# A change to a kernel

A Trainium2 kernel in raw Bass. Each change is traced through the code before it is run; then its result is given, and at the end why.

## The inputs

From the reference program:

~~~python
D_MODEL = 1024
BATCH = 1
SEQ = 512
DEPTH = 2
DEC_BATCH = 1
DEC_SEQ = 32
PAST_LEN = 128
CHUNK = 64
N_PAIRS = DEPTH // 2
EPS = 1e-6
NEG_INF = -1e30
ROPE_THETA = 500000.0
HEAD_DIM = 64
ROT_DIM = HEAD_DIM // 4
Q_BLOCK = 128
POOL_WINDOWS = (2, 4, 8, 16)
POOL_GROUP = D_MODEL // 8
D_A = len(POOL_WINDOWS) * POOL_GROUP
POOL_STATE = max(POOL_WINDOWS) - 1
H_B = D_MODEL // 128
HKV_B = 2
GQA_B = H_B // HKV_B
WINDOW = 128
WIN_CHUNKS = WINDOW // CHUNK
D_B = H_B * HEAD_DIM
D_EVEN_IN = D_A + D_B + 2 * HKV_B * HEAD_DIM
H_C = 4
DK_C = 64
DV_C = 128
GATE_RANK = 16
GATE_NORM = 16.0
D_CQK = H_C * DK_C
D_C = H_C * DV_C
H_D = 4
HD_D = 64
D_D = H_D * 2 * HD_D
D_ODD_IN = 2 * D_CQK + 2 * D_C + GATE_RANK + 3 * D_D
D_FF = 2816
CONV_W = 3
kernel_name = 'hybrid_streaming_encoder_step'
_drawn_inputs = setup_inputs
def setup_inputs(seed: int = 0) -> dict:
    key = jax.random.key(seed)
    ks = iter(list(jax.random.split(key, 32)))
    def nrm(shape, scale):
        return scale * jax.random.normal(next(ks), shape, jnp.float32)
    def gain(shape):
        return 1.0 + 0.05 * jax.random.normal(next(ks), shape, jnp.float32)
    swa_rows = min(WINDOW, PAST_LEN)
    return {
        'x_prompt': nrm((BATCH, SEQ, D_MODEL), 1.0),
        'x_sample': nrm((DEC_BATCH, DEC_SEQ, D_MODEL), 1.0),
        'cache_pool': nrm((N_PAIRS, DEC_BATCH, POOL_STATE, D_A), 1.0),
        'cache_swa_k': nrm((N_PAIRS, DEC_BATCH, swa_rows, HKV_B, HEAD_DIM), 1.0),
        'cache_swa_v': nrm((N_PAIRS, DEC_BATCH, swa_rows, HKV_B, HEAD_DIM), 1.0),
        'state_gla': nrm((N_PAIRS, DEC_BATCH, H_C, DK_C, DV_C), 0.5),
        'cache_diff_k': nrm((N_PAIRS, DEC_BATCH, PAST_LEN, H_D, 2, HD_D), 1.0),
        'cache_diff_v': nrm((N_PAIRS, DEC_BATCH, PAST_LEN, H_D, 2 * HD_D), 1.0),
        'cache_ffn_conv': nrm((DEPTH, DEC_BATCH, CONV_W - 1, D_FF), 1.0),
        'norm_mix_w': gain((DEPTH, D_MODEL)),
        'norm_ffn_w': gain((DEPTH, D_MODEL)),
        'final_norm_w': gain((D_MODEL,)),
        'even_w_in': nrm((N_PAIRS, D_MODEL, D_EVEN_IN), D_MODEL ** -0.5),
        'pool_w': nrm((N_PAIRS, len(POOL_WINDOWS), POOL_GROUP, POOL_GROUP), POOL_GROUP ** -0.5),
        'pool_scale': gain((N_PAIRS, D_A)),
        'swa_sinks': nrm((N_PAIRS, H_B), 1.0),
        'even_w_out': nrm((N_PAIRS, D_A + D_B, D_MODEL), (D_A + D_B) ** -0.5),
        'odd_w_in': nrm((N_PAIRS, D_MODEL, D_ODD_IN), D_MODEL ** -0.5),
        'gla_w_gate2': nrm((N_PAIRS, GATE_RANK, D_CQK), GATE_RANK ** -0.5),
        'gla_b_gate': nrm((N_PAIRS, D_CQK), 0.1),
        'gla_norm_w': gain((N_PAIRS, DV_C)),
        'diff_lambda': nrm((N_PAIRS, 4, HD_D), 0.1),
        'diff_norm_w': gain((N_PAIRS, 2 * HD_D)),
        'odd_w_out': nrm((N_PAIRS, D_C + D_D, D_MODEL), (D_C + D_D) ** -0.5),
        'ffn_w_up': nrm((DEPTH, D_MODEL, 2 * D_FF), D_MODEL ** -0.5),
        'ffn_conv_w': nrm((DEPTH, CONV_W, D_FF), 0.5),
        'ffn_conv_b': nrm((DEPTH, D_FF), 0.02),
        'ffn_w_down': nrm((DEPTH, D_FF, D_MODEL), D_FF ** -0.5),
    }
def setup_inputs(seed=0):
    import zlib
    import numpy as np
    out = dict(_drawn_inputs(seed))
    spreads = {}
    factors = {'swa_sinks': 8.0, 'gla_norm_w': 3.62, 'diff_norm_w': 3.914, 'ffn_conv_b': 3.719}
    for name, (base, spread) in spreads.items():
        noise = np.random.default_rng([zlib.crc32(name.encode()), seed]).standard_normal(out[name].shape)
        drawn = base * np.exp(spread * noise) if base else spread * noise
        out[name] = jnp.asarray(drawn.astype(out[name].dtype))
    for name, factor in factors.items():
        out[name] = (out[name] * factor).astype(out[name].dtype)
    return out
~~~

## The kernel

This version passes the check below. Parts that the changes do not touch are left out, as marked.

~~~python
import math
from contextlib import ExitStack
import concourse.bass as bass
import numpy as np
from concourse import mybir
F32 = mybir.dt.float32
F32R = mybir.dt.float32r
BF16 = mybir.dt.bfloat16
ALU = mybir.AluOpType
ACT = mybir.ActivationFunctionType
AX = mybir.AxisListType
P = 128
D, SEQ, SMP, PAST = 1024, 512, 32, 128
T = SEQ + SMP
HALF = T // 2
KC = D // P
FF = 2816
FC = FF // P
CHUNK = 64
EPS = 1e-6
NEG = -1e30
LAMBDA_INIT = 0.8 - 0.6 * math.exp(-0.3 * 1)
POOL_W = (2, 4, 8, 16)
PS = 15
UE = PS + SEQ + PS + SMP
GE = 2 + SEQ + 2 + SMP
CO = SEQ + 2 + SMP
KEYS = SEQ + PAST + SMP
THETA, ROT = 500000.0, 16
EVEN_IN, ODD_IN, OUT, UP, DOWN_PARTS = 10, 25, 8, 2 * FC, 3
DOWN = KC * DOWN_PARTS
S_EVEN_OUT = EVEN_IN
S_UP = [EVEN_IN + OUT, 0]
S_DOWN = [S_UP[0] + UP, 0]
S_ODD_IN = S_DOWN[0] + DOWN
S_ODD_OUT = S_ODD_IN + ODD_IN
S_UP[1] = S_ODD_OUT + OUT
S_DOWN[1] = S_UP[1] + UP
NSLAB = S_DOWN[1] + DOWN
RING, RAW = 4, 2
COLS = {}
# ... lines 42 to 47 left out
NCONST = _at
ODD_CHUNKS = (["cr"] + ["cq"] * 2 + ["ck"] * 2 + ["cv"] * 4 + ["dv"] * 4 + ["cg"] * 4 + ["dk"] * 4 + ["dq"] * 4)
EVEN_CHUNKS = ["u"] * 4 + ["v", "k"] + ["q"] * 4
V_KW0, V_ALL = 9, 11
T_STATES = [2, 4, 6, 8, 9]
X_ODD = 3 * KC
NEVEN, NODD, NOUT = 5, 4, 23
PARTNER = [(k + 8) % 16 if k < 16 else k for k in range(32)]
GLA_SLOT0 = 14
TILES = [(t * P, P if t < 4 else SMP) for t in range(5)]
def build(nc, io):
    ctx = ExitStack()
    with ctx:
        base = 16512
        top = [base]
        def at(name, shape, dt, offset):
            return nc.alloc_sbuf_tensor_at(name, shape, dt, offset=offset)
        def sb(name, shape, dt=F32):
            size = int(np.prod(shape[1:])) * (2 if dt == BF16 else 4)
            size = (size + 31) // 32 * 32
            t = at(name, shape, dt, top[0])
            top[0] += size
            return t
# ... lines 71 to 99 left out
        def const(name, *shape):
            a, b = COLS[name]
            v = consts[:, a:b]
            if len(shape) == 2:
                v = v.rearrange("p (a b) -> p a b", a=shape[0])
            if len(shape) == 3:
                v = v.rearrange("p (a b c) -> p a b c", a=shape[0], b=shape[1])
            return v
# ... lines 108 to 111 left out
        def region(prefix, start, end):
            here = [start]
            def take(name, shape):
                t = at(prefix + name, shape, F32, here[0])
                here[0] += (int(np.prod(shape[1:])) * 4 + 31) // 32 * 32
                assert here[0] <= end, name
                return t
            return take
# ... lines 120 to 161 left out
        psum = ctx.enter_context(nc.psum_tensor("psum", [P, 8, 512], F32))
        def pair(k):
            return psum[:, 2 * k:2 * k + 2, 0:HALF]
        def pieces(k):
            return [(psum[:, 2 * k, 0:HALF], 0, HALF),
                    (psum[:, 2 * k + 1, 0:SEQ - HALF], HALF, SEQ - HALF),
                    (psum[:, 2 * k + 1, SEQ - HALF:HALF], SEQ, SMP)]
        def halves(v):
            return v.rearrange("p (h t) -> p h t", h=2)
        def sem(name):
            return ctx.enter_context(nc.semaphore(name))
# ... lines 173 to 205 left out
        EU = [(b, g) for b in range(5) for g in range(2)]
        OU = [(b, h) for b in range(5) for h in range(4)]
        def even_block(b):
            if b == 4:
                return (SEQ, SMP), (SEQ, PAST + SMP), [("cache", P), (4, SMP)]
            lo = max(b - 1, 0)
            return (b * P, P), (lo * P, (b + 1 - lo) * P), [(t, P) for t in range(lo, b + 1)]
        def odd_block(b):
            if b == 4:
                return (SEQ, SMP), (SEQ, PAST + SMP), [("cache", P), (4, SMP)]
            return (b * P, P), (0, (b + 1) * P), [(t, P) for t in range(b + 1)]
        def s_even(u):
            b = u % 2
            return psum[:, 2 * b:2 * b + 2, :].rearrange("p c (h k) -> p (c h) k", h=2)
        class Order:
            def __init__(self, eng, own):
                self.eng, self.own, self.n = eng, own, {}
                self.last = None
            def __call__(self, ins, sem_=None):
                s = self.own if sem_ is None else sem_
                ins.then_inc(s, 1)
                self.n[s.name] = self.n.get(s.name, 0) + 1
                self.last = (s, self.n[s.name])
                return self.n[s.name]
            def wait(self):
                self.eng.wait_ge(*self.last)
        def settle(eng):
            eng.wait_ge(in_const, 16)
# ... lines 234 to 237 left out
            def load(s, r):
                sp.dma_start(w_raw[:, r], io["weights"][s]).then_inc(in_w[r], 16)
# ... lines 240 to 258 left out
            def split(i, k, first=False):
                s = RING * i + k
                pool.wait_ge(in_w[k % RAW], (RING // RAW) * 16 * i + 16 * (k // RAW + 1))
                if not first:
                    pool.wait_ge(ticks, 1)
                    pool.wait_ge(slab_done, s - RING + 1)
                    pool.tensor_tensor(tick[:, :], tick[:, :], tick[:, :], ALU.mult).then_inc(ticks, 1)
                pool.tensor_scalar(w_hi[:, k], w_raw[:, k % RAW], 1.0, 0.0, ALU.mult, ALU.add).then_inc(w_hi_done, 1)
                pool.wait_ge(w_hi_done, s + 1)
                pool.tensor_tensor(w_lo[:, k], w_raw[:, k % RAW], w_hi[:, k].bitcast(F32),
                                   ALU.subtract).then_inc(w_ready, 1)
# ... lines 270 to 277 left out
        def _(pe):
            def tiles(acc, s, pairs, first, last):
                for n, (kt, xh, xl) in enumerate(pairs):
                    wh = w_hi[:, s % RING, kt * P:(kt + 1) * P]
                    wl = w_lo[:, s % RING, kt * P:(kt + 1) * P]
                    for half in range(2):
                        cols = slice(half * HALF, (half + 1) * HALF)
                        out = psum[:, 2 * acc + half, 0:HALF]
                        pe.matmul(out, wh, xh[:, cols], start=first and n == 0, stop=False)
                        pe.matmul(out, wh, xl[:, cols], start=False, stop=False)
                        ins = pe.matmul(out, wl, xh[:, cols], start=False, stop=last and n == len(pairs) - 1)
                return ins
            def h_tiles(c0, c1):
                return [(c, h_hi[:, c], h_lo[:, c]) for c in range(c0, c1)]
            def total(n, acc):
                pe.wait_ge(sum_add, KC * (n + 1))
                for half in range(2):
                    ins = pe.matmul(psum[:, 2 * acc + half, 0:HALF], ones, sumsq[:, half * HALF:(half + 1) * HALF],
                                    start=True, stop=True)
                ins.then_inc(sum_ready, 1)
            def in_projection(n_norm, s0, ev0, chunks, side):
                for n in range(chunks):
                    pe.wait_ge(w_ready, s0 + n + 1)
                    if n >= 2:
                        pe.wait_ge(evac, ev0 + n - 1)
                    for c in range(KC):
                        if n == 0:
                            pe.wait_ge(h_ready, KC * n_norm + c + 1)
                        ins = tiles(2 + n % 2, s0 + n, h_tiles(c, c + 1), c == 0, c == KC - 1)
                    ins.then_inc(slab_done, 1)
                    side(n)
            def out_chunk(s, m, acc, yh, yl, c0):
                pe.wait_ge(w_ready, s + 1)
                part = [(4 * (m % 2) + c, yh[:, c0 + c], yl[:, c0 + c]) for c in range(4)]
                tiles(acc, s, part, True, True).then_inc(slab_done if m % 2 else mid_done, 1)
            def ffn(layer, n_norm, upd0):
                s0, d0, f0 = S_UP[layer], S_DOWN[layer], FC * layer
                def up(i, k, fresh=False):
                    pe.wait_ge(w_ready, RING * i + (s0 + k + 1))
                    if not fresh:
                        pe.wait_ge(y_f if k % 2 else gate_out, 2 * i + (f0 + k // 2 - 1))
                    tiles(k, s0 + k, h_tiles(0, KC), True, True).then_inc(slab_done, 1)
# ... lines 320 to 373 left out
            def even_scores(u):
                b, g = EU[u]
                (q0, nq), (k0, nk), _ = even_block(b)
                if u < 2:
# ... lines 378 to 382 left out
                S = s_even(u)
# ... lines 384 to 393 left out
            even_scores(1)
            for u, (b, g) in enumerate(EU):
                (q0, nq), _, runs = even_block(b)
                pe.wait_ge(p_norm, u + 1)
# ... lines 398 to 412 left out
                for kb, (t, kn) in enumerate(runs):
                    v = e_vc[0:kn, 64 * g:64 * g + 64] if t == "cache" else e_v[0:kn, t, 64 * g:64 * g + 64]
                    ins = pe.matmul(psum[64 * g:64 * g + 64, 4, 0:4 * nq], v, probsT[u % 2][0:kn, kb, 0:4 * nq],
                                    start=kb == 0, stop=kb == len(runs) - 1)
                ins.then_inc(o_ready, 1)
                if u + 2 < len(EU):
                    even_scores(u + 2)
            pe.wait_ge(y_lo_done, 9)
# ... lines 421 to 427 left out
            def turn(n, src, waits):
                for s, v in waits:
                    pe.wait_ge(s, v)
                for t, (c, w) in enumerate(TILES):
                    ins = pe.transpose(psum[0:w, t // 4, (t % 4) * P:(t % 4 + 1) * P], src[:, c:c + w], ident)
                ins.then_inc(turned, 1)
# ... lines 434 to 514 left out
            def odd_scores(u):
                b, h = OU[u]
                (q0, nq), (k0, nk), _ = odd_block(b)
                if u < 2:
# ... lines 519 to 523 left out
                for c in range(2):
                    rows = slice(64 * c, 64 * c + 64)
                    S = psum[0:nq, 2 * (u % 2) + c, 0:nk]
# ... lines 527 to 533 left out
            odd_scores(1)
            for u, (b, h) in enumerate(OU):
                (q0, nq), _, runs = odd_block(b)
                pe.wait_ge(p_norm, 10 + u + 1)
# ... lines 538 to 551 left out
                for kb, (t, kn) in enumerate(runs):
                    v = d_vc[0:kn, h * P:(h + 1) * P] if t == "cache" else o_dv[0:kn, t, h * P:(h + 1) * P]
                    ins = pe.matmul(psum[:, 4, h * nq:(h + 1) * nq], v, probsT[u % 2][0:kn, 0, kb * nq:(kb + 1) * nq],
                                    start=kb == 0, stop=kb == len(runs) - 1)
                ins.then_inc(o_ready, 1)
                if u + 2 < len(OU):
                    odd_scores(u + 2)
                if h == 3:
# ... lines 560 to 571 left out
        def _(ac):
            o = Order(ac, act)
            loop = [None]
            def square(c, n, i=None):
                if i is not None:
                    settle(ac)
                o(ac.activation(sq[:, c % 2], x[:, c] if i is None else x[:, 4 * i + c], ACT.Square), sq_ready)
            def norm(n, acc):
                ac.wait_ge(sum_ready, n + 1)
                o(ac.activation(halves(rstd), pair(acc), ACT.Sqrt, bias=eps, scale=1.0 / D), rms_ready)
                if n < 4:
                    for c in range(KC):
                        ac.wait_ge(h_f, KC * n + c + 1)
                        o(ac.activation(h_hi[:, c], sq[:, c % 2], ACT.Copy), h_hi_done)
            def group_copy(dst, acc, gap):
                for n, (src, c, w) in enumerate(pieces(acc)):
                    at_ = c + gap + (gap if c >= SEQ else 0)
                    ins = ac.activation(dst[:, at_:at_ + w], src, ACT.Copy)
                return ins
            def dma(dst, src, s):
                ac.dma_start(dst, src).then_inc(s, 16)
# ... lines 593 to 619 left out
            def out_squares(n, upd0):
                for m in range(KC):
                    ac.wait_ge(x_upd, upd0 + m + 1)
                    ac.wait_ge(sum_add, KC * n + m - 1)
                    square(m, n)
            dma(consts[:, :], io["consts"], in_const)
            dma(e_wpool[:, :, :], io["pool_w"], in_even)
            dma(e_vc[:, :], io["swa_v"], in_even)
            dma(e_rope[:, :, :], io["rope"], in_even)
            dma(e_kT[:, SEQ:SEQ + PAST], io["swa_k"], in_even)
            dma(e_u[:, :, PS + SEQ:2 * PS + SEQ], io["pool_past"], in_even)
            ac.wait_ge(in_x, 16)
            for c in range(KC):
                if c >= 2:
                    ac.wait_ge(sum_add, c - 1)
                square(c, 0)
            ac.wait_ge(in_const, 16)
            norm(0, 0)
            for n, kind in enumerate(EVEN_CHUNKS):
                ac.wait_ge(slab_done, n + 1)
                acc = 2 + n % 2
                if kind == "u":
                    group_copy(e_u[:, n], acc, PS).then_inc(evac, 1)
                elif kind == "v":
                    ac.activation(halves(e_vT[:, :]), pair(acc), ACT.Copy).then_inc(evac, 1)
                else:
                    if n >= 7:
                        ac.wait_ge(rope_done, n - 6)
                    ac.activation(halves(ez[:, n % 2]), pair(acc), ACT.Copy).then_inc(evac, 1)
                if n == 5:
                    ac.wait_ge(turned, 1)
                    ac.activation(e_v[:, 0:4], psum[:, 0, :].rearrange("p (t f) -> p t f", t=4), ACT.Copy)
                    ac.activation(e_v[0:SMP, 4], psum[0:SMP, 1, 0:P], ACT.Copy).then_inc(v_out, 1)
                if n >= 6:
                    g = n - 6
                    ac.wait_ge(side_mm, g + 1)
                    ac.activation(halves(y_hi[:, g]), pair((g + 1) % 2), ACT.Copy,
                                  scale=const("pool_scale")[:, g:g + 1]).then_inc(y_hi_done, 1)
            dma(io["pool_new"][:, :, 0], e_u[:, :, SEQ:SEQ + PS], out_done)
            dma(io["pool_new"][:, :, 1], e_u[:, :, UE - PS:UE], out_done)
            ac.wait_ge(v_out, 1)
            dma(io["swa_v_new"][0], e_v[:, 3], out_done)
            dma(io["swa_v_new"][1, 0:P - SMP], e_vc[SMP:P, :], out_done)
            dma(io["swa_v_new"][1, P - SMP:P], e_v[0:SMP, 4], out_done)
            ac.wait_ge(rope_done, 1)
            dma(io["swa_k_new"][:, 0], e_kT[:, SEQ - P:SEQ], out_done)
            dma(io["swa_k_new"][:, 1], e_kT[:, KEYS - P:KEYS], out_done)
            def even_exp(u):
                b, g = EU[u]
                (_, nq), (_, nk), _ = even_block(b)
                sm = small[0:nq, u % 2]
                ac.wait_ge(negm, u + 1)
                if u >= 2:
                    ac.wait_ge(p_turned, u - 1)
                S = s_even(u)
                for j in range(4):
                    o(ac.activation(probs[u % 2][0:nq, j * 256:j * 256 + nk], S[0:nq, j, 0:nk], ACT.Exp,
                                    bias=sm[:, 4 + j:5 + j], scale=0.125, accum_out=sm[:, 8 + j:9 + j]))
                ac.activation(sm[:, 16:20], sm[:, 12:16], ACT.Exp).then_inc(e_ready, 1)
            even_exp(0)
            for u, (b, g) in enumerate(EU):
                (q0, nq), _, runs = even_block(b)
                if u + 1 < len(EU):
                    even_exp(u + 1)
                ac.wait_ge(p_turned, u + 1)
                if u >= 2:
                    ac.wait_ge(o_ready, u - 1)
                for kb, (_, kn) in enumerate(runs):
                    ins = ac.activation(probsT[u % 2][0:kn, kb, 0:4 * nq], psum[0:kn, 2 * (u % 2) + kb, 0:4 * nq],
                                        ACT.Copy)
                ins.then_inc(pT_out, 1)
                if g == 1:
                    ac.wait_ge(o_ready, u + 1)
                    ac.activation(h_hi[:, 4:8, q0:q0 + nq], psum[:, 4, 0:4 * nq].rearrange("p (j q) -> p j q", j=4),
                                  ACT.Copy).then_inc(y_hi_done, 1)
            out_squares(1, KC)
            norm(1, 0)
            ac.wait_ge(out_done, 16 * 7)
            ffn(0, 1, 2 * KC)
            ac.wait_ge(x_upd, 3 * KC)
            dma(o_wg[0:16, :], io["gate_w"], in_odd)
            dma(o_rope[:, :, :], io["rope"], in_odd)
            dma(o_lp[:, :], io["lambda"], in_odd)
            dma(o_s_in[:, :], io["state"], in_odd)
            dma(io["tails"][:, 0], tails[:, :, :], out_done)
            norm(2, 2)
            for n, kind in enumerate(ODD_CHUNKS):
                ac.wait_ge(slab_done, S_ODD_IN + n + 1)
                acc = 2 + n % 2
                src = pair(acc)
                if kind == "cr":
                    ac.activation(halves(o_cr[0:16, :]), src[0:16], ACT.Copy).then_inc(evac, 1)
                elif kind == "cq":
                    ac.activation(halves(o_q[:, n - 1]), src, ACT.Copy, scale=0.125).then_inc(evac, 1)
                elif kind == "ck":
                    ac.activation(halves(o_k[:, n - 3]), src, ACT.Copy).then_inc(evac, 1)
                elif kind == "cg":
                    ac.activation(halves(o_sg[:, n - 13]), src, ACT.Silu).then_inc(evac, 1)
                else:
                    if 7 <= n < 13:
                        ac.wait_ge(turned, n - 5)
                    elif n in (17, 18):
                        ac.wait_ge(turned, 9)
                    elif n > 18:
                        ac.wait_ge(rope_done, 5 + n - 18)
                    ac.activation(halves(oz[:, n % 2]), src, ACT.Copy).then_inc(evac, 1)
                if n == 0:
                    ac.wait_ge(lam_sum, 1)
                    ac.activation(lam[:, 2:4], lam[:, 0:2], ACT.Exp).then_inc(lam_exp, 1)
                if n == 2:
                    for j in range(2):
                        gt = gate_tmp[j]
                        ac.wait_ge(gate_z, j + 1)
                        o(ac.activation(gt[:, 1], gt[:, 1], ACT.Exp, scale=-1.0))
                        o.wait()
                        ac.activation(gt[:, 1], gt[:, 1], ACT.Ln, bias=1.0).then_inc(gate_l, 1)
                if n == 3:
                    for j in range(2):
                        gt = gate_tmp[j]
                        ac.wait_ge(cum_ready, j + 1)
                        o(ac.activation(gt[:, 0], gt[:, 2], ACT.Exp, scale=1.0 / 16))
                        o(ac.activation(gt[:, 3], gt[:, 2], ACT.Exp, scale=-1.0 / 16))
                        ac.activation(gt[:, 1], gt[:, 1], ACT.Exp, scale=1.0 / 16).then_inc(decays, 1)
                if 6 <= n < 14:
                    dst, h = (o_cv, n - 6) if n < 10 else (o_dv, n - 10)
                    ac.wait_ge(turned, n - 4)
                    o(ac.activation(dst[:, 0:4, h * P:(h + 1) * P],
                                    psum[:, 0, :].rearrange("p (t f) -> p t f", t=4), ACT.Copy))
                    ac.activation(dst[0:SMP, 4, h * P:(h + 1) * P], psum[0:SMP, 1, 0:P], ACT.Copy).then_inc(v_out, 1)
                if n == 12:
                    ac.wait_ge(side_mm, 6)
                    ac.activation(o_kw[:, 0:4].rearrange("p (c t) f -> p c (t f)", c=2), psum[:, 2:4, :], ACT.Copy)\
                        .then_inc(v_out, 1)
                if n == 13:
                    ac.wait_ge(side_mm, 7)
                    ac.activation(o_kw[0:SMP, 4], psum[0:SMP, 2, 0:256], ACT.Copy).then_inc(v_out, 1)
                    ac.wait_ge(v_out, V_ALL)
                    dma(io["diff_v_new"][0:SEQ].rearrange("(t p) f -> p t f", p=P), o_dv[:, 0:4], out_done)
                    dma(io["diff_v_new"][SEQ:T], o_dv[0:SMP, 4], out_done)
                if n >= GLA_SLOT0:
                    k = n - GLA_SLOT0
                    t = (k - 1) // 2
                    if k % 2 == 1:
                        w = TILES[t][1]
                        ac.wait_ge(og_ready, t + 1)
                        if t >= 1:
                            ac.wait_ge(head_sum, t)
                        ac.activation(sq_h[:, 0:4 * w].rearrange("p (c n) -> p c n", c=2), psum[:, 2:4, 0:2 * w],
                                      ACT.Square).then_inc(hsq_ready, 1)
                    elif k >= 2:
                        c0, w = TILES[t]
                        ac.wait_ge(head_sum, t + 1)
                        o(ac.activation(r_h[:, 0:4 * w].rearrange("p (c n) -> p c n", c=2),
                                        psum[:, 2:4, 256:256 + 2 * w], ACT.Ln, bias=eps, scale=1.0 / P))
                        o.wait()
                        ac.activation(r_h[:, 0:4 * w], r_h[:, 0:4 * w], ACT.Exp, scale=-0.5).then_inc(hrms_ready, 1)
                        ac.wait_ge(head_y, t + 1)
                        ac.activation(y_hi[:, 0:4, c0:c0 + w], head_t[:, 0:4 * w].rearrange("p (e q) -> p e q", e=4),
                                      ACT.Copy).then_inc(y_hi_done, 1)
                if n == 14:
                    ac.wait_ge(gla_in, 2)
                    dma(d_kT[:, :, SEQ:SEQ + PAST], io["diff_k"], in_cache)
                    dma(d_vc[:, :], io["diff_v"], in_cache)
            dma(io["state_new"][:, 0], o_st[:, 0], out_done)
            dma(io["state_new"][:, 1], o_s_out[:, :], out_done)
            dma(io["diff_k_new"][:, :, 0:SEQ], d_kT[:, :, 0:SEQ], out_done)
            dma(io["diff_k_new"][:, :, SEQ:T], d_kT[:, :, SEQ + PAST:KEYS], out_done)
            def odd_exp(u):
                b, h = OU[u]
                (_, nq), (_, nk), _ = odd_block(b)
                sm = small[0:nq, u % 2]
                ac.wait_ge(negm, 10 + u + 1)
                if u >= 2:
                    ac.wait_ge(p_turned, 10 + u - 1)
                for c in range(2):
                    ins = ac.activation(probs[u % 2][0:nq, c * 512:c * 512 + nk], psum[0:nq, 2 * (u % 2) + c, 0:nk],
                                        ACT.Exp, bias=sm[:, 4 + c:5 + c], scale=0.125, accum_out=sm[:, 8 + c:9 + c])
                ins.then_inc(e_ready, 1)
            def odd_heads(b):
                (q0, nq), _, _ = odd_block(b)
                ac.wait_ge(head_sum, 5 + b + 1)
                o(ac.activation(r_h[:, 0:4 * nq], psum[:, 5, 0:4 * nq], ACT.Ln, bias=eps, scale=1.0 / P))
                o.wait()
                ac.activation(r_h[:, 0:4 * nq], r_h[:, 0:4 * nq], ACT.Exp, scale=-0.5).then_inc(hrms_ready, 1)
                ac.wait_ge(head_y, 5 + b + 1)
                ac.activation(h_hi[:, 4:8, q0:q0 + nq], head_t[:, 0:4 * nq].rearrange("p (h q) -> p h q", h=4),
                              ACT.Copy).then_inc(y_hi_done, 1)
            odd_exp(0)
            for u, (b, h) in enumerate(OU):
                (q0, nq), _, runs = odd_block(b)
                if u + 1 < len(OU):
                    odd_exp(u + 1)
                ac.wait_ge(p_turned, 10 + u + 1)
                ac.wait_ge(o_ready, 10 + u - 1)
                bank = psum[:, 2 * (u % 2), :]
                if b < 4:
                    n = len(runs) * P
                    ac.activation(probsT[u % 2][:, 0, 0:n], bank[:, 0:n], ACT.Copy).then_inc(pT_out, 1)
                else:
                    ac.activation(probsT[u % 2][:, 0, 0:nq], bank[:, 0:nq], ACT.Copy)
                    ac.activation(probsT[u % 2][0:SMP, 0, nq:2 * nq], bank[0:SMP, nq:2 * nq], ACT.Copy)\
                        .then_inc(pT_out, 1)
                if h == 3:
                    ac.wait_ge(o_ready, 10 + u + 1)
                    ac.wait_ge(head_sum, 5 + b)
                    ac.activation(sq_h[:, 0:4 * nq], psum[:, 4, 0:4 * nq], ACT.Square).then_inc(hsq_ready, 1)
                if h == 0 and b >= 1:
                    odd_heads(b - 1)
            odd_heads(4)
            out_squares(3, X_ODD + KC)
            norm(3, 0)
            ac.wait_ge(out_done, 16 * 14)
            ffn(1, 3, X_ODD + 2 * KC)
            dma(io["tails"][:, 1], tails[:, :, :], out_done)
            norm(4, 2)
        @block.vector
        def _(ve):
            o = Order(ve, vec)
            def clear_sum(n):
                if n:
                    ve.wait_ge(sum_ready, n)
                o(ve.memset(sumsq[:, :], 0.0))
            def add_square(c, n, i=0):
                ve.wait_ge(sq_ready, 4 * i + (KC * n + c + 1))
                ve.tensor_tensor(sumsq[:, :], sumsq[:, :], sq[:, c % 2], ALU.add).then_inc(sum_add, 1)
            def norm(n):
                ve.wait_ge(rms_ready, n + 1)
                o(ve.reciprocal(rstd[:, :], rstd[:, :]))
                o.wait()
                def low(c):
                    ve.wait_ge(h_hi_done, KC * n + c + 1)
                    ve.tensor_tensor(h_lo[:, c], sq[:, c % 2], h_hi[:, c].bitcast(F32), ALU.subtract).then_inc(h_ready, 1)
                for c in range(KC):
                    if c >= 2:
                        ve.wait_ge(h_ready, KC * n + c - 1)
                    ve.scalar_tensor_tensor(sq[:, c % 2], x[:, c], norm_w[:, n, c:c + 1], rstd[:, :],
                                            ALU.mult, ALU.mult).then_inc(h_f, 1)
                    if c:
                        low(c - 1)
                low(KC - 1)
            def add_out(slab, value, acc, m):
                ve.wait_ge(slab, value)
                ve.tensor_tensor(halves(x[:, m]), halves(x[:, m]), pair(acc), ALU.add).then_inc(x_upd, 1)
            def out_first(s0, m, mid0, upd0):
                if m >= 0:
                    add_out(slab_done if m % 2 else mid_done, (s0 if m % 2 else mid0) + m // 2 + 1, 3, m)
            def out_second(s0, mid0, upd0, n):
                for m in range(KC):
                    add_out(slab_done if m % 2 else mid_done, (s0 + 4 if m % 2 else mid0 + 4) + m // 2 + 1, 2 + m % 2, m)
                    add_square(m, n)
            def ffn(layer, n_norm, upd0):
                s0, d0, f0 = S_UP[layer], S_DOWN[layer], FC * layer
                def chunk(i, p):
                    f = 2 * i + p
                    one = slice(f, f + 1) if isinstance(i, int) else bass.ds(f, 1)
                    g, c = gate[p], conv[p]
                    def tap(j):
                        return conv_w[:, layer, one, j]
                    ve.wait_ge(gate_out, 2 * i + (f0 + p + 1))
                    settle(ve)
                    ve.tensor_copy(g[:, SEQ + 2:SEQ + 4].unsqueeze(1), conv_past[:, layer, one, :]).then_inc(vec, 1)
                    ve.tensor_copy(tails[:, one, 0:2], g[:, SEQ:SEQ + 2].unsqueeze(1)).then_inc(vec, 1)
                    ve.tensor_copy(tails[:, one, 2:4], g[:, GE - 2:GE].unsqueeze(1)).then_inc(vec, 1)
                    at_ = 12 * i + (vec0 + 6 * p)
                    ve.wait_ge(vec, at_ + 3)
                    ve.tensor_scalar(c[:, :], g[:, 0:CO], tap(0), None, ALU.mult).then_inc(vec, 1)
                    ve.wait_ge(vec, at_ + 4)
# ... lines 887 to 938 left out
            def rotate(z, swapped, rope, kT, qT_dst):
                o(ve.stream_shuffle(swapped, z, PARTNER))
                o.wait()
                o(ve.tensor_tensor(z, z, rope[:, 0], ALU.mult))
                o(ve.tensor_tensor(swapped, swapped, rope[:, 1], ALU.mult))
                o.wait()
                if kT is None:
                    o(ve.tensor_tensor(qT_dst, z, swapped, ALU.add), rope_done)
                else:
                    o(ve.tensor_tensor(kT[:, 0:SEQ], z[:, 0:SEQ], swapped[:, 0:SEQ], ALU.add))
                    o(ve.tensor_tensor(kT[:, SEQ + PAST:KEYS], z[:, SEQ:T], swapped[:, SEQ:T], ALU.add), rope_done)
            for n in range(EVEN_IN):
# ... lines 951 to 957 left out
                        dst = e_w[:, k % 2]
                        lo = 2 * w - 1
                        o.wait()
                        o(ve.tensor_tensor(dst[:, lo:UE], src[:, lo:UE], src[:, lo - w:UE - w], ALU.add))
                        src, w, k = dst, 2 * w, k + 1
                    o.wait()
                    o(ve.scalar_tensor_tensor(e_diff[:, n, 0:SEQ], src[:, PS:PS + SEQ], 1.0 / w, u[:, PS:PS + SEQ],
                                              ALU.mult, ALU.subtract))
                    o(ve.scalar_tensor_tensor(e_diff[:, n, SEQ:T], src[:, UE - SMP:UE], 1.0 / w, u[:, UE - SMP:UE],
                                              ALU.mult, ALU.subtract))
                    o.wait()
                    o(ve.tensor_tensor(e_diff[:, n, 0:16], src[:, PS:PS + 16],
                                       const("inv_count")[:, 16 * n:16 * n + 16], ALU.mult))
                    o.wait()
                    o(ve.tensor_tensor(e_diff[:, n, 0:16], e_diff[:, n, 0:16], u[:, PS:PS + 16], ALU.subtract),
                      diff_ready)
                if n >= 5:
                    ve.wait_ge(evac, n + 1)
                    if n > 5:
                        o.wait()
                    rotate(ez[:, n % 2], e_swap[:, :], e_rope, e_kT if n == 5 else None, e_qT[:, max(n - 6, 0)])
                if n >= 6:
                    g = n - 6
                    ve.wait_ge(y_hi_done, g + 1)
                    o(ve.scalar_tensor_tensor(halves(y_lo[:, g]), pair((g + 1) % 2), const("pool_scale")[:, g:g + 1],
                                              halves(y_hi[:, g]).bitcast(F32), ALU.mult, ALU.subtract), y_lo_done)
            def even_max(u):
                b, g = EU[u]
                (_, nq), (_, nk), _ = even_block(b)
                sm = small[0:nq, u % 2]
                sink = const("sinks")[0:nq, 4 * g:4 * g + 4]
                ve.wait_ge(s_ready, u + 1)
                o(ve.tensor_reduce(sm[:, 0:4], s_even(u)[0:nq, :, 0:nk], AX.X, ALU.max))
                o.wait()
                o(ve.scalar_tensor_tensor(sm[:, 0:4], sm[:, 0:4], 0.125, sink, ALU.mult, ALU.max))
                o.wait()
                o(ve.tensor_scalar(sm[:, 4:8], sm[:, 0:4], -1.0, None, ALU.mult))
                o(ve.tensor_tensor(sm[:, 12:16], sink, sm[:, 0:4], ALU.subtract), negm)
            def even_normalise(u):
                b, g = EU[u]
                (_, nq), (_, nk), _ = even_block(b)
                sm = small[0:nq, u % 2]
                ve.wait_ge(e_ready, u + 1)
                o(ve.tensor_tensor(sm[:, 20:24], sm[:, 8:12], sm[:, 16:20], ALU.add))
                o.wait()
                o(ve.reciprocal(sm[:, 20:24], sm[:, 20:24]))
                o.wait()
                pr = probs[u % 2][0:nq, :].rearrange("p (h k) -> p h k", h=4)[:, :, 0:nk]
                o(ve.tensor_tensor(pr, pr, sm[:, 20:24].unsqueeze(2).broadcast_to([nq, 4, nk]), ALU.mult), p_norm)
            def low(b, src):
                (q0, nq), _, _ = odd_block(b)
                o(ve.tensor_tensor(h_lo[:, 4:8, q0:q0 + nq], src, h_hi[:, 4:8, q0:q0 + nq].bitcast(F32),
                                   ALU.subtract), y_lo_done)
            def even_low(b):
                (_, nq), _, _ = even_block(b)
                ve.wait_ge(y_hi_done, 4 + b + 1)
                low(b, psum[:, 4, 0:4 * nq].rearrange("p (j q) -> p j q", j=4))
            even_max(0)
            for u, (b, g) in enumerate(EU):
                if u + 1 < len(EU):
                    even_max(u + 1)
                even_normalise(u)
                if g == 0 and b >= 1:
                    even_low(b - 1)
                if u <= KC:
                    out_first(S_EVEN_OUT, u - 1, 0, 0)
            even_low(4)
            clear_sum(1)
            o.wait()
            for m in range(KC):
                add_out(slab_done if m % 2 else mid_done, (S_EVEN_OUT + 4 if m % 2 else 4) + m // 2 + 1, 2 + m % 2, m)
                ve.wait_ge(sum_add, KC + m)
                add_square(m, 1)
            norm(1)
            ve.wait_ge(out_done, 16 * 7)
            ffn(0, 1, 2 * KC)
            norm(2)
            ve.wait_ge(in_odd, 16 * NODD)
            lp = o_lp[:, :].rearrange("p (a b d) -> p a b d", a=2, b=2)
            o(ve.tensor_tensor(lp[:, :, 0], lp[:, :, 0], lp[:, :, 1], ALU.mult))
            o.wait()
            o(ve.tensor_reduce(lam[:, 0:2], lp[:, :, 0], AX.X, ALU.add), lam_sum)
            o(ve.tensor_scalar(dnorm[:, :], const("diff_norm"), 1.0 - LAMBDA_INIT, None, ALU.mult))
            ve.wait_ge(lam_exp, 1)
            o(ve.tensor_tensor(lam[:, 4:5], lam[:, 2:3], lam[:, 3:4], ALU.subtract))
            o.wait()
            o(ve.tensor_scalar(lam[:, 5:6], lam[:, 4:5], LAMBDA_INIT, None, ALU.add))
            state_n = [0]
            for n in range(ODD_IN):
                if n == 1:
                    o.wait()
                    o(ve.memset(rstd[:, :], 1.0))
                    o.wait()
                    o(ve.memset(rstd[:, 0:SEQ].rearrange("p (n c) -> p n c", c=CHUNK)[:, :, 0:1], 0.0))
                    o(ve.memset(rstd[:, SEQ:SEQ + 1], 0.0))
                    o(ve.memset(o_st[:, 0], 0.0))
                    ve.wait_ge(side_mm, 5)
                    for j in range(2):
                        gt = gate_tmp[j]
                        o(ve.tensor_scalar(halves(gt[:, 0]), pair(j), const("b_gate")[:, j:j + 1], None, ALU.add))
                        o.wait()
                        o(ve.scalar_tensor_tensor(gt[:, 1], gt[:, 0], -1.0, gt[:, 0], ALU.mult, ALU.max), gate_z)
                if n == 2:
                    for j in range(2):
                        gt = gate_tmp[j]
                        ve.wait_ge(gate_l, j + 1)
                        o(ve.scalar_tensor_tensor(gt[:, 0], gt[:, 0], 0.0, gt[:, 1], ALU.min, ALU.subtract))
                        o.wait()
                        o(ve.tensor_tensor_scan(gt[:, 2], rstd[:, :], gt[:, 0], 0.0, ALU.mult, ALU.add))
                        o.wait()
                        for c0, nc_, w in ((0, SEQ // CHUNK, CHUNK), (SEQ, 1, SMP)):
                            cum = gt[:, 2, c0:c0 + nc_ * w].rearrange("p (n c) -> p n c", c=w)
                            last = cum[:, :, w - 1:w].broadcast_to([P, nc_, w])
                            ins = ve.tensor_tensor(gt[:, 1, c0:c0 + nc_ * w].rearrange("p (n c) -> p n c", c=w),
                                                   last, cum, ALU.subtract)
                            o(ins, cum_ready if c0 else None)
                if n == 4:
                    ve.wait_ge(evac, EVEN_IN + 5)
                    for j in range(2):
                        gt = gate_tmp[j]
                        ve.wait_ge(decays, j + 1)
                        o(ve.tensor_copy(elast[:, j, 0:8].unsqueeze(2),
                                         gt[:, 0, 0:SEQ].rearrange("p (n c) -> p n c", c=CHUNK)[:, :, CHUNK - 1:CHUNK]))
                        o(ve.tensor_copy(elast[:, j, 8:9], gt[:, 0, T - 1:T]))
                        o(ve.tensor_tensor(o_q[:, j], o_q[:, j], gt[:, 0], ALU.mult))
# ... lines 1083 to 1090 left out
                if n >= GLA_SLOT0:
# ... lines 1092 to 1102 left out
                        if t < 5:
                            c0, w = TILES[t]
                            ve.wait_ge(att_ready, t + 1)
                            o.wait()
                            o(ve.tensor_tensor(att_m[0:w, 0:4 * w].rearrange("k (p j q) -> k p j q", p=2, j=2),
                                               psum[0:w, 0:2, 0:2 * w].rearrange("k p (j q) -> k p j q", j=2),
                                               causal[0:w, 0:w].unsqueeze(1).unsqueeze(1).broadcast_to([w, 2, 2, w]),
                                               ALU.mult), att_out)
                            for cc in range(2 if t < 4 else 1):
                                n_ = 2 * t + cc
                                s_in = o_s_in if t == 4 else o_st[:, n_ % 4]
                                s_out = o_s_out if t == 4 else o_st[:, (n_ + 1) % 4]
                                o.wait()
                                for j in range(2):
                                    cols = slice(j * P, (j + 1) * P)
                                    o(ve.scalar_tensor_tensor(s_out[:, cols], s_in[:, cols], elast[:, j, n_:n_ + 1],
                                                              psum[:, cc, 256 + j * P:256 + (j + 1) * P],
                                                              ALU.mult, ALU.add), st_ready if j else None)
                    else:
                        t = (k - 1) // 2
                        c0, w = TILES[t]
                        ve.wait_ge(og_ready, t + 1)
                        ve.wait_ge(evac, EVEN_IN + 17)
                        ve.wait_ge(hsq_ready, t + 1)
                        for p in range(2):
                            o(ve.scalar_tensor_tensor(
                                head_t[:, 2 * w * p:2 * w * (p + 1)].rearrange("p (j q) -> p j q", j=2),
                                psum[:, 2 + p, 0:2 * w].rearrange("p (j q) -> p j q", j=2), const("gla_norm"),
                                o_sg[:, 2 * p:2 * p + 2, c0:c0 + w], ALU.mult, ALU.mult), og_read if p else None)
            def odd_max(u):
                b, h = OU[u]
                (_, nq), (_, nk), _ = odd_block(b)
                sm = small[0:nq, u % 2]
                ve.wait_ge(s_ready, 10 + u + 1)
                o(ve.tensor_reduce(sm[:, 0:2], psum[0:nq, 2 * (u % 2):2 * (u % 2) + 2, 0:nk], AX.X, ALU.max))
                o.wait()
                o(ve.tensor_scalar(sm[:, 4:6], sm[:, 0:2], -0.125, None, ALU.mult), negm)
            def odd_normalise(u):
                b, h = OU[u]
                (_, nq), (_, nk), _ = odd_block(b)
                sm = small[0:nq, u % 2]
                ve.wait_ge(e_ready, 10 + u + 1)
                o(ve.reciprocal(sm[:, 20:22], sm[:, 8:10]))
                o.wait()
                o(ve.tensor_tensor(sm[:, 22:23], sm[:, 21:22], lam[0:nq, 5:6], ALU.mult))
                o.wait()
                p0, p1 = probs[u % 2][0:nq, 0:nk], probs[u % 2][0:nq, 512:512 + nk]
                o(ve.tensor_scalar(p1, p1, sm[:, 22:23], None, ALU.mult))
                o.wait()
                o(ve.scalar_tensor_tensor(p0, p0, sm[:, 20:21], p1, ALU.mult, ALU.subtract), p_norm)
            def odd_heads(b):
                (_, nq), _, _ = odd_block(b)
                ve.wait_ge(hrms_ready, 5 + b + 1)
                o(ve.scalar_tensor_tensor(head_t[:, 0:4 * nq], psum[:, 4, 0:4 * nq], dnorm[:, :], r_h[:, 0:4 * nq],
                                          ALU.mult, ALU.mult), head_y)
                ve.wait_ge(y_hi_done, 14 + b + 1)
                low(b, head_t[:, 0:4 * nq].rearrange("p (h q) -> p h q", h=4))
            odd_max(0)
            for u, (b, h) in enumerate(OU):
                if u + 1 < len(OU):
                    odd_max(u + 1)
                odd_normalise(u)
                if h == 0 and b >= 1:
                    odd_heads(b - 1)
                if u % 2 == 1 and u // 2 < KC:
                    out_first(S_ODD_OUT, u // 2, KC, 0)
            odd_heads(4)
            ve.wait_ge(head_sum, 10)
            o(ve.memset(sumsq[:, :], 0.0))
            o.wait()
            for m in range(KC):
                add_out(slab_done if m % 2 else mid_done, (S_ODD_OUT + 4 if m % 2 else KC + 4) + m // 2 + 1, 2 + m % 2, m)
                ve.wait_ge(sum_add, 3 * KC + m)
                add_square(m, 3)
            norm(3)
            ve.wait_ge(out_done, 16 * 14)
            ffn(1, 3, X_ODD + 2 * KC)
            ve.wait_ge(rms_ready, 5)
            o(ve.reciprocal(rstd[:, :], rstd[:, :]))
            o.wait()
            for c in range(KC):
                ve.scalar_tensor_tensor(x[:, c], x[:, c], norm_w[:, 4, c:c + 1], rstd[:, :],
                                        ALU.mult, ALU.mult).then_inc(y_out, 1)
_INS = {"x": (P, KC, T), "weights": (NSLAB, P, 1024), "consts": (P, NCONST), "pool_w": (P, 4, P),
        "swa_v": (P, P), "rope": (P, 2, T), "swa_k": (P, P), "pool_past": (P, 4, PS), "gate_w": (16, 256),
        "lambda": (P, 256), "state": (P, 256), "diff_k": (P, 4, P), "diff_v": (P, 512)}
_OUTS = {"y": (P, KC * T), "pool_new": (P, 4, 2, PS), "swa_v_new": (2, P, P), "swa_k_new": (P, 2, P),
         "state_new": (P, 2, 256), "diff_k_new": (P, 4, T), "diff_v_new": (T, 512), "tails": (P, 2, FC, 4)}
def lay_out(i):
    f = {k: np.asarray(v) for k, v in i.items()}
    out = {}
    tok = np.concatenate([f["x_prompt"][0], f["x_sample"][0]])
    out["x"] = np.ascontiguousarray(tok.T.reshape(KC, P, T).transpose(1, 0, 2))
    w = np.zeros((NSLAB, P, KC, P), np.float32)
    def columns(m):
        return m.reshape(m.shape[0] // P, P, m.shape[1] // P, P).transpose(2, 1, 0, 3)
    e = f["even_w_in"][0]
    q = e[:, 512:1024].reshape(D, 2, 4, 64).transpose(0, 2, 1, 3).reshape(D, 512)
    w[0:EVEN_IN] = columns(np.concatenate([e[:, 0:512], e[:, 1152:1280], e[:, 1024:1152], q], 1))
    def out_slabs(m, s):
        for half in range(2):
            t = m[512 * half:512 * (half + 1)].reshape(4, P, 4, 2, P)
            w[s + 4 * half:s + 4 * half + 4] = t.transpose(2, 1, 3, 0, 4).reshape(4, P, KC, P)
    eo = f["even_w_out"][0]
    eo = np.concatenate([eo[0:512], eo[512:].reshape(2, 4, 64, D).transpose(1, 0, 2, 3).reshape(512, D)])
    out_slabs(eo, S_EVEN_OUT)
    oi = f["odd_w_in"][0]
    swap = [0, 2, 1, 3]
    heads = lambda m: m.reshape(D, 4, P)[:, swap].reshape(D, 512)
    cr = np.zeros((D, P), np.float32)
    cr[:, 0:16] = oi[:, 1536:1552]
    w[S_ODD_IN:S_ODD_OUT] = columns(np.concatenate(
        [cr, oi[:, 0:512], heads(oi[:, 512:1024]), oi[:, 2576:3088], heads(oi[:, 1024:1536]),
         oi[:, 2064:2576], oi[:, 1552:2064]], 1))
    oo = f["odd_w_out"][0]
    out_slabs(np.concatenate([oo[0:512].reshape(4, P, D)[swap].reshape(512, D), oo[512:]]), S_ODD_OUT)
    for n in range(2):
        up = columns(f["ffn_w_up"][n])
        w[S_UP[n]:S_UP[n] + UP:2] = up[0:FC]
        w[S_UP[n] + 1:S_UP[n] + UP:2] = up[FC:]
        down = columns(f["ffn_w_down"][n])
        for part in range(DOWN_PARTS):
            k = min(8, FC - 8 * part)
            w[S_DOWN[n] + part:S_DOWN[n] + DOWN:DOWN_PARTS, :, 0:k] = down[:, :, 8 * part:8 * part + k]
    out["weights"] = w.reshape(NSLAB, P, 1024)
    c = np.zeros((P, NCONST), np.float32)
    def put(name, v):
        c[:, COLS[name][0]:COLS[name][1]] = v
    def chunked(v):
        return v.reshape(-1, P).T
# ... lines 1233 to 1278 left out
    def g(n):
        s = slice(0, SEQ) if n == 0 else slice(SEQ, T)
        return (pool[n], k[n], v[n], st[n], dk[s][None, None], dv[s][None, None], ffn[n])
    return tuple(np.ascontiguousarray(a) for a in (y[None, 0:SEQ], y[None, SEQ:T], *g(0), *g(1)))
def kernel(**inputs):
    import concourse.bacc as bacc
    from concourse.bass_utils import run_bass_kernel_spmd
    nc = bacc.Bacc("TRN2", target_bir_lowering=False, num_devices=1)
    arrays = lay_out(inputs)
    io = {n: nc.dram_tensor(f"in_{n}", s, F32, kind="ExternalInput").ap() for n, s in _INS.items()}
    io |= {n: nc.dram_tensor(f"out_{n}", s, F32, kind="ExternalOutput").ap() for n, s in _OUTS.items()}
    build(nc, io)
    r = run_bass_kernel_spmd(nc, [{f"in_{n}": arrays[n] for n in _INS}], core_ids=[0])
    return take_out({n: r.results[0][f"out_{n}"] for n in _OUTS})
~~~

## The check

Each version is built for the chip and then run in the instruction-level simulator with its race detector on. The run must end, and the outputs must be finite and agree with the reference within bounds. A version can fail by a data race, a semaphore race, a deadlock, NaN or inf, wrong values, a read of memory that it has not written, or a refusal by the build. The simulator fills memory that was never written with NaN and refuses most reads of bytes that still belong to an earlier tile.

## Change 1, to the kernel above

~~~diff
--- before.py
+++ after.py
@@ -677,10 +677,9 @@
                                     bias=sm[:, 4 + j:5 + j], scale=0.125, accum_out=sm[:, 8 + j:9 + j]))
                 ac.activation(sm[:, 16:20], sm[:, 12:16], ACT.Exp).then_inc(e_ready, 1)
             even_exp(0)
+            even_exp(1)
             for u, (b, g) in enumerate(EU):
                 (q0, nq), _, runs = even_block(b)
-                if u + 1 < len(EU):
-                    even_exp(u + 1)
                 ac.wait_ge(p_turned, u + 1)
                 if u >= 2:
                     ac.wait_ge(o_ready, u - 1)
@@ -692,6 +691,8 @@
                     ac.wait_ge(o_ready, u + 1)
                     ac.activation(h_hi[:, 4:8, q0:q0 + nq], psum[:, 4, 0:4 * nq].rearrange("p (j q) -> p j q", j=4),
                                   ACT.Copy).then_inc(y_hi_done, 1)
+                if u + 2 < len(EU):
+                    even_exp(u + 2)
             out_squares(1, KC)
             norm(1, 0)
             ac.wait_ge(out_done, 16 * 7)
@@ -805,10 +806,9 @@
                 ac.activation(h_hi[:, 4:8, q0:q0 + nq], head_t[:, 0:4 * nq].rearrange("p (h q) -> p h q", h=4),
                               ACT.Copy).then_inc(y_hi_done, 1)
             odd_exp(0)
+            odd_exp(1)
             for u, (b, h) in enumerate(OU):
                 (q0, nq), _, runs = odd_block(b)
-                if u + 1 < len(OU):
-                    odd_exp(u + 1)
                 ac.wait_ge(p_turned, 10 + u + 1)
                 ac.wait_ge(o_ready, 10 + u - 1)
                 bank = psum[:, 2 * (u % 2), :]
@@ -823,6 +823,8 @@
                     ac.wait_ge(o_ready, 10 + u + 1)
                     ac.wait_ge(head_sum, 5 + b)
                     ac.activation(sq_h[:, 0:4 * nq], psum[:, 4, 0:4 * nq], ACT.Square).then_inc(hsq_ready, 1)
+                if u + 2 < len(OU):
+                    odd_exp(u + 2)
                 if h == 0 and b >= 1:
                     odd_heads(b - 1)
             odd_heads(4)
@@ -1013,14 +1015,15 @@
                 ve.wait_ge(y_hi_done, 4 + b + 1)
                 low(b, psum[:, 4, 0:4 * nq].rearrange("p (j q) -> p j q", j=4))
             even_max(0)
+            even_max(1)
             for u, (b, g) in enumerate(EU):
-                if u + 1 < len(EU):
-                    even_max(u + 1)
                 even_normalise(u)
                 if g == 0 and b >= 1:
                     even_low(b - 1)
                 if u <= KC:
                     out_first(S_EVEN_OUT, u - 1, 0, 0)
+                if u + 2 < len(EU):
+                    even_max(u + 2)
             even_low(4)
             clear_sum(1)
             o.wait()
@@ -1158,14 +1161,15 @@
                 ve.wait_ge(y_hi_done, 14 + b + 1)
                 low(b, head_t[:, 0:4 * nq].rearrange("p (h q) -> p h q", h=4))
             odd_max(0)
+            odd_max(1)
             for u, (b, h) in enumerate(OU):
-                if u + 1 < len(OU):
-                    odd_max(u + 1)
                 odd_normalise(u)
                 if h == 0 and b >= 1:
                     odd_heads(b - 1)
                 if u % 2 == 1 and u // 2 < KC:
                     out_first(S_ODD_OUT, u // 2, KC, 0)
+                if u + 2 < len(OU):
+                    odd_max(u + 2)
             odd_heads(4)
             ve.wait_ge(head_sum, 10)
             o(ve.memset(sumsq[:, :], 0.0))
~~~

### Trace

1. Hunks in order, all reordering, with no operand or wait value edited.
 - Scalar, even: `even_exp(1)` is added before the loop. The `even_exp(u + 1)` at the loop head goes and `even_exp(u + 2)` comes at the loop foot. Touches `probs`, `small`, PSUM banks 0-3, `negm`, `p_turned`, `e_ready`.
 - Scalar, odd: the same for `odd_exp`. The new call stands before `if h == 0 and b >= 1: odd_heads(b - 1)`. Also touches `head_sum`, `hrms_ready`, `head_y`, `y_hi_done`.
 - Vector, even: the same for `even_max`, now after `even_low` and `out_first`. Touches `small`, `s_ready`, `negm`.
 - Vector, odd: the same for `odd_max`, now after `odd_heads` and `out_first`.

2. Scalar, even. Write E for `even_exp`, C for the `probsT` copy, H for the `h_hi` copy at g == 1.
 - Before: E0, (E1, C0), (E2, C1, H), (E3, C2), (E4, C3, H), ...
 - After: E0, E1, (C0, E2), (C1, H, E3), (C2, E4), ...
 - Flattened, both read E0 E1 C0 E2 C1 H E3 C2 E4 C3 H.
 - Last trips: before gives (E9, C8), (C9, H). After gives u=7 (C7, H, E9), u=8 (C8) as 10 < 10 is false, u=9 (C9, H).
 The instruction streams are identical, waits included, since each wait sits inside its function or beside its copy. Nothing changes here.

3. Vector, even. Does moving `even_max` behind `even_low` delay anything? Write M, N, L, F for max, normalise, low, out_first.
 - Before: M0, (M1, N0, F), (M2, N1, F), (M3, N2, L0, F), (M4, N3, F).
 - After: M0, M1, (N0, F, M2), (N1, F, M3), (N2, L0, F, M4).
 - Flattened: M0 M1 N0 F M2 N1 F M3 N2 L0 F M4, the same both times.
 The foot of trip u directly precedes the head of trip u+1, so this hunk is a pure rewrite. `Order.last` also takes the same values at each `o.wait()`, because the calls come in the same sequence.

4. Vector, odd. Write M, N, G for `odd_max`, `odd_normalise`, `odd_heads`, and F for `out_first`.
 - Before, around u=4 (b=1, h=0): (M4, N3, F), (M5, N4, G0), (M6, N5, F).
 - After: (N3, F, M5), (N4, G0, M6), (N5, F, M7).
 - Flattened both: N3 F M5 N4 G0 M6 N5 F.
 Again the same stream. The fact to carry on: M6 stands after G0 on the Vector queue, in both versions.

5. Scalar, odd. Write E for `odd_exp`, C for the copy, Q for the h == 3 square, G for `odd_heads`.
 - Before, u=3..5: (E4, C3, Q), (E5, C4, G0), (E6, C5).
 - After, u=2..5: (C2, E4), (C3, Q, E5), (C4, E6, G0), (C5, E7).
 - Flattened before: E4 C3 Q E5 C4 G0 E6 C5. Flattened after: E4 C3 Q E5 C4 E6 G0 C5.
 This one differs: E6 now precedes G0. In the other three hunks the new call is the very last statement of the loop body; here it is not, as the `odd_heads(b - 1)` branch follows it. The same swap occurs at u=8 (E10 before G1), u=12 (E14 before G2) and u=16 (E18 before G3).

6. Can E6 proceed before Scalar has issued G0? Its waits:
 - `ac.wait_ge(negm, 10 + u + 1)` with u=6 needs negm >= 17.
 - `ac.wait_ge(p_turned, 10 + u - 1)` needs 15, the transposes of unit 4. C4 has already waited for `p_turned` at 10+4+1 = 15, so that one is met.
 The count of negm: the even phase posts one per `even_max`, ten in all. `odd_max(u)` posts one each, so M0..M5 bring it to 16. The seventeenth is posted by M6 alone.

7. Can Vector reach M6? It must pass G0 first. Vector's `odd_heads(0)` opens with `ve.wait_ge(hrms_ready, 5 + b + 1)`, so hrms_ready >= 6.
 The count of hrms_ready: in the gated-attention section Scalar posts it for even k >= 2, where k = n - 14 and n runs to 24, thus k = 2, 4, 6, 8, 10, five posts. The sixth comes from Scalar's `odd_heads(0)`: `ac.activation(r_h[:, 0:4 * nq], ..., ACT.Exp, scale=-0.5).then_inc(hrms_ready, 1)`. That instruction is now behind E6 on the Scalar stream.

8. Is there a way round? Scalar stops at E6's wait for negm 17. Vector stops in G0's wait for hrms_ready 6. Each engine has one in-order instruction stream; the Trainium skill's architecture page gives each engine its own sequencer and program counter, with engines meeting only through semaphores, so neither wait can be overtaken by a later instruction of the same engine. Another producer of either semaphore would be needed. The printed posts fit the wait constants exactly: ten plus one per odd unit for negm, five plus one per block for hrms_ready. The left-out parts belong to the tensor engine's scores and side work, the ffn and similar; none is needed to explain these counts, and in the passing kernel a surplus post would break the printed targets' meaning.

9. Does everything before that point run? Up to C4 the Scalar stream equals the old one, and Vector's equals the old one throughout. So N4 posts, the tensor engine turns unit 4, and C4 copies. Q at u=3 has posted `hsq_ready`, so head_sum for block 0 may arrive, but Scalar never gets to consume it. M6 is never reached. No earlier access changed order, so no race, unwritten read or wrong value is introduced ahead of the stop.

10. Might the p_turned wait and the `small` slot in E6 have raised a separate issue? E6 writes `probs[0]` after unit 4's transposes, and reads `sm` of slot 0 after M6. Both are ordered by its own waits, so the swap would be harmless for data. Its fault lies only in the wait for negm.

11. Weighing: three hunks leave the streams unchanged. The odd Scalar hunk closes a cycle at u=4: E6 waits for M6, M6 sits behind Vector's G0, G0 waits for Scalar's G0, and that sits behind E6. It does not depend on timing. The forecast is a deadlock at the first block boundary of the odd attention.

Verdict before the run: it deadlocks (chance of passing: 2 in 100).

### Result

The version deadlocked.

~~~text
DeadlockException: Deadlock detected!
simulate(): machine quiescent with 54 timeline(s) still parked — deadlock:
  core 0 I-220: parked on SemWait { wait: SyncWait { sync_type: semaphore, id: 110, ant_name: Some("slab_done"), wait_mode: sem_ge_reg, wait_value: None, wait_reg: Some("Pool_tmp_217") }, receive_overhead_ns: 35 }
  core 0 I-4115: parked on SemWait { wait: SyncWait { sync_type: semaphore, id: 154, ant_name: Some("head_y"), wait_mode: sem_ge_imm, wait_value: Some(6), wait_reg: None }, receive_overhead_ns: 29 }
[cut]
~~~

## Trying a fix

Steps 5 to 8 found this cycle. The cut message shows I-4115 parked on `head_y` at 6, the post of Vector's `odd_heads(0)`; the waiter likely stands in a left-out tensor line. I-220, on `slab_done`, is downstream. `odd_exp(u + 2)` must follow Scalar's `odd_heads(b - 1)`.

~~~diff
--- before.py
+++ after.py
@@ -824,8 +824,8 @@
                     ac.wait_ge(head_sum, 5 + b)
                     ac.activation(sq_h[:, 0:4 * nq], psum[:, 4, 0:4 * nq], ACT.Square).then_inc(hsq_ready, 1)
+                if h == 0 and b >= 1:
+                    odd_heads(b - 1)
                 if u + 2 < len(OU):
                     odd_exp(u + 2)
-                if h == 0 and b >= 1:
-                    odd_heads(b - 1)
             odd_heads(4)
             out_squares(3, X_ODD + KC)
~~~

Scalar now runs copy 4, `odd_heads(0)`, then `odd_exp(6)`, so `hrms_ready` reaches 6 before Scalar waits for `negm` 17. With the new call last in the loop body, all four sections flatten to the instruction streams of the passing kernel, the final trips included. No count, buffer or wait changes, so a hidden second fault is very unlikely. Chance of passing: 98 in 100.

The patched version passed the check.

The pass confirms that placing Scalar's `odd_heads(b - 1)` before `odd_exp(u + 2)` removes the deadlock; it was not run on a chip. The patch cures the fault. It gives up the one real reordering, `odd_exp(6)` ahead of `odd_heads(0)` and its later kin, while the loop rewrite stays. That the `head_y` waiter is a tensor line was a guess at left-out lines. No other place needs mending, and no hunk was tested alone.

## Why change 1 failed

The deciding rule is instruction order, read from the code, with the Trainium skill's statement in its PSUM page that the ScalarE and VectorE queues are strict FIFO: a post that stands behind a blocked wait on its own engine cannot release it. Before the change, Scalar's `odd_heads(b - 1)` ended the h == 0 trip of blocks 1 to 4, ahead of the next `odd_exp`, in step with Vector. A chip would hang too, by that rule; not run.

The trace in hindsight. The forecast was right. Step 5 decided it by flattening the Scalar stream, and steps 6 and 7 closed the cycle; their counts recount correctly. Step 5's "In the other three hunks" and step 11's "three hunks leave the streams unchanged" miscount: the printed diff has six hunks, forming four reordered groups, three of them inert. Step 8 rested partly on a guess that the left-out parts post neither semaphore beyond the printed counts. The deadlock and the pass of the patched version support it, though the printed message does not show the two waits. No second fault showed.

To carry over. When a software-pipelined call moves from the head of the next trip to the foot of this one, flatten each engine's stream and look for any conditional call at the loop's end that it now precedes. Such a swap deadlocks where a wait of the moved call can be met only after a post of the call it passed, directly or through other engines; where no such dependency exists, and all waits are `wait_ge` and all posts increments as in this kernel, the swap cannot deadlock.
